# A change to a kernel

A Trainium2 kernel in raw Bass. Each change is traced through the code before it is run; then its result is given, and at the end why.

## The inputs

From the reference program:

~~~python
D_MODEL = 1024
BATCH = 1
SEQ = 512
DEPTH = 1
DEC_BATCH = 1
DEC_SEQ = 1024
PAST_LEN = 128
MIX_DIM = D_MODEL
POOL_WINDOWS = (2, 4, 8, 16)
N_POOL_GROUPS = len(POOL_WINDOWS)
POOL_DIM = MIX_DIM // 2
POOL_GROUP_DIM = POOL_DIM // N_POOL_GROUPS
N_HEADS = 8
QK_NOPE_DIM = 64
QK_ROPE_DIM = 32
V_HEAD_DIM = 64
ATTN_DIM = N_HEADS * V_HEAD_DIM
Q_LORA_RANK = 384
KV_LORA_RANK = 256
ROPE_THETA = 10000.0
Q_BLOCK = 128
IN_PROJ_DIM = POOL_DIM + Q_LORA_RANK + KV_LORA_RANK + QK_ROPE_DIM
N_EXPERTS = 16
CAPACITY_FACTOR = 2
FFN_HIDDEN = 512
LN_EPS = 1e-5
RMS_EPS = 1e-6
DEEPNORM_ALPHA = (2.0 * DEPTH) ** 0.25
DEEPNORM_BETA = (8.0 * DEPTH) ** -0.25
kernel_name = "hybrid_pool_mla_expert_choice_encoder"
_drawn_inputs = setup_inputs
def setup_inputs(seed: int = 0) -> dict:
    key = jax.random.key(seed)
    ks = jax.random.split(key, 24)
    f32 = jnp.float32
    L = DEPTH
    def nrm(k, shape, scale):
        return jax.random.normal(k, shape, f32) * scale
    return {
        "x_prompt": jax.random.normal(ks[0], (BATCH, SEQ, D_MODEL), f32),
        "x_sample": jax.random.normal(ks[1], (DEC_BATCH, DEC_SEQ, D_MODEL), f32),
        "ln_in_g": 1.0 + nrm(ks[2], (D_MODEL,), 0.02),
        "ln_in_b": nrm(ks[3], (D_MODEL,), 0.02),
        "w_in": nrm(ks[4], (L, D_MODEL, IN_PROJ_DIM), D_MODEL ** -0.5),
        "w_pool": nrm(ks[5], (L, N_POOL_GROUPS, POOL_GROUP_DIM, POOL_GROUP_DIM), POOL_GROUP_DIM ** -0.5),
        "pool_scale": 1.0 + nrm(ks[6], (L, POOL_DIM), 0.1),
        "q_norm_g": 1.0 + nrm(ks[7], (L, Q_LORA_RANK), 0.02),
        "w_uq": nrm(ks[8], (L, Q_LORA_RANK, N_HEADS * (QK_NOPE_DIM + QK_ROPE_DIM)), Q_LORA_RANK ** -0.5),
        "kv_norm_g": 1.0 + nrm(ks[9], (L, KV_LORA_RANK), 0.02),
        "w_ukv": nrm(ks[10], (L, KV_LORA_RANK, N_HEADS * (QK_NOPE_DIM + V_HEAD_DIM)), KV_LORA_RANK ** -0.5),
        "w_o": nrm(ks[11], (L, MIX_DIM, D_MODEL), MIX_DIM ** -0.5 * DEEPNORM_BETA),
        "ln1_g": 1.0 + nrm(ks[12], (L, D_MODEL), 0.02),
        "ln1_b": nrm(ks[13], (L, D_MODEL), 0.02),
        "w_router": nrm(ks[14], (L, D_MODEL, N_EXPERTS), D_MODEL ** -0.5),
        "w_gate": nrm(ks[15], (L, N_EXPERTS, D_MODEL, FFN_HIDDEN), D_MODEL ** -0.5),
        "w_up": nrm(ks[16], (L, N_EXPERTS, D_MODEL, FFN_HIDDEN), D_MODEL ** -0.5),
        "w_down": nrm(ks[17], (L, N_EXPERTS, FFN_HIDDEN, D_MODEL), FFN_HIDDEN ** -0.5 * DEEPNORM_BETA),
        "ln2_g": 1.0 + nrm(ks[18], (L, D_MODEL), 0.02),
        "ln2_b": nrm(ks[19], (L, D_MODEL), 0.02),
    }
def setup_inputs(seed=0):
    import zlib
    import numpy as np
    out = dict(_drawn_inputs(seed))
    spreads = {}
    factors = {'ln_in_b': 2.879,
     'q_norm_g': 8.0,
     'kv_norm_g': 8.0,
     'ln2_g': 24.351,
     'ln2_b': 23.88,
     'pool_scale': 4.472,
     'ln1_g': 2.677,
     'ln1_b': 3.73}
    for name, (base, spread) in spreads.items():
        noise = np.random.default_rng([zlib.crc32(name.encode()), seed]).standard_normal(out[name].shape)
        drawn = base * np.exp(spread * noise) if base else spread * noise
        out[name] = __import__('jax').numpy.asarray(drawn.astype(out[name].dtype))
    for name, factor in factors.items():
        out[name] = (out[name] * factor).astype(out[name].dtype)
    return out
~~~

## The kernel

This version passes the check below. Parts that the changes do not touch are left out, as marked.

~~~python
from contextlib import ExitStack
import concourse.bass as bass
from concourse import mybir
import numpy as np
F32, F32R, U32, I32 = mybir.dt.float32, mybir.dt.float32r, mybir.dt.uint32, mybir.dt.int32
ALU, ACT, AX = mybir.AluOpType, mybir.ActivationFunctionType, mybir.AxisListType
P = 128
D = 1024
S_SAMPLE, S_PROMPT = 1024, 512
T = S_SAMPLE + S_PROMPT
N_TILES = T // P
SAMPLE_TILES = S_SAMPLE // P
POOL_WINDOWS = (2, 4, 8, 16)
POOL_DIM, GROUP = 512, 128
N_HEADS, NOPE, ROPE, V_DIM = 8, 64, 32, 64
QK = NOPE + ROPE
Q_RANK, KV_RANK = 384, 256
# ... lines 18 to 24 left out
QT_, KVT_ = Q_RANK // P, KV_RANK // P
# ... lines 26 to 28 left out
    def sb(self, name, shape, dt=F32):
        return self.ctx.enter_context(self.nc.sbuf_tensor(name, shape, dt))
    def ps(self, name, shape=(P, 512)):
        return self.ctx.enter_context(self.nc.psum_tensor(name, list(shape), F32))
    def sem(self, name):
        self.sems.append(self.ctx.enter_context(self.nc.semaphore(name)))
        return self.sems[-1]
# ... lines 36 to 53 left out
def phase_project(nc, ident, dram):
    with ExitStack() as ctx:
        m = Scope(nc, ctx)
        x_in = m.sb("x_in", [P, 2, D])
        x0 = m.sb("x0", [P, 2, D])
# ... lines 59 to 77 left out
        qT, kvT = m.sb("qT", [P, QT_, 2 * P]), m.sb("kvT", [P, KVT_, 2 * P])
        kvT_hi, kvT_lo = m.sb("kvT_hi", [P, 2, KVT_, P], F32R), m.sb("kvT_lo", [P, 2, KVT_, P], F32R)
        krT = m.sb("krT", [P, 2 * P])
        uT = m.sb("uT", [P, 4, 2 * P])
# ... lines 82 to 104 left out
        N_BLOCKS = N_TILES // 2
        PAIRS = N_BLOCKS // 2
# ... lines 107 to 111 left out
        def _(sp):
# ... lines 113 to 139 left out
            def step(i, rows_of_tile, last=False):
                for b in range(2):
# ... lines 142 to 149 left out
                    cols = bass.ds(j * 2 * P, 2 * P)
# ... lines 151 to 262 left out
        def _(dve):
# ... lines 264 to 289 left out
            def scale_latents(j, s, position):
# ... lines 291 to 302 left out
                half = ROPE // 2
                both = k_rope[:, s, :].rearrange("p (d c) -> p d c", d=2)
# ... lines 305 to 438 left out
def phase_attention(nc, ident, dram):
    with ExitStack() as ctx:
        m = Scope(nc, ctx)
        BLK = 512
        PAIRS, BLOCKS, UNITS = N_HEADS // 2, 6, 12
        steps = [(b, [t]) if b % 3 < 2 else (b, [2 * t, 2 * t + 1])
                 for b in range(BLOCKS) for t in range(4 if b % 3 < 2 else 2)]
        STEPS, HALVES = len(steps), 2 * len(steps)
        first_step = [[b for b, _ in steps].index(b) for b in range(BLOCKS)]
        unit_of = [2 * b + tiles[0] // 2 for b, tiles in steps]
        last_step = [max(n for n in range(STEPS) if unit_of[n] == u) for u in range(UNITS)]
        V_STEP = 2
        def is_prompt(n):
            return steps[n][0] % 3 == 2
# ... lines 453 to 460 stand in the diff
        qn_hi, qn_lo = m.sb("qn_hi", [P, QT_, T], F32R), m.sb("qn_lo", [P, QT_, T], F32R)
        kvn_hi, kvn_lo = m.sb("kvn_hi", [P, KVT_, T], F32R), m.sb("kvn_lo", [P, KVT_, T], F32R)
        k_hi, k_lo = m.sb("k_hi", [P, 2, T], F32R), m.sb("k_lo", [P, 2, T], F32R)
        q_hi, q_lo = m.sb("q_hi", [P, 2, BLK], F32R), m.sb("q_lo", [P, 2, BLK], F32R)
        q_table, q_work, q_moved = m.sb("q_table", [P, S_SAMPLE]), m.sb("q_work", [P, BLK]), m.sb("q_moved", [ROPE, BLK])
        v_parts = m.sb("v_hi_lo", [P, N_TILES, 2, 2, V_DIM], F32R)
        v_raw = m.sb("v_raw", [P, N_TILES, 2, V_DIM])
        probs = m.sb("probs", [P, 2, S_SAMPLE])
# ... lines 469 to 480 stand in the diff
        u_in, sum_a, sum_b = m.sb("u_in", [P, W_MAX]), m.sb("window_a", [P, W_MAX]), m.sb("window_b", [P, W_MAX])
        inv_count = m.sb("inv_count", [P, S_SAMPLE])
        ps_s = [m.ps(f"ps_scores{s}", (P, 1024)) for s in range(2)]
        ps_t = [m.ps(f"ps_probsT{s}") for s in range(2)]
        ps_k = [ps_s[0][:, 0:BLK], ps_s[0][:, BLK:2 * BLK], ps_s[1][:, 0:BLK]]
        ps_q, ps_o = m.ps("ps_q"), m.ps("ps_o")
# ... lines 487 to 493 left out
        k_done, k_hi_done, k_lo_done = m.sem("b_k_done"), m.sem("b_k_hi_done"), m.sem("b_k_lo_done")
        q_done, q_rotated, q_shifted = m.sem("b_q_done"), m.sem("b_q_rotated"), m.sem("b_q_shifted")
# ... lines 496 to 503 stand in the diff
        PIECE = T // 2
        piece_raw = m.sb("piece_raw", [P, RING - 2, PIECE])
        pieces = [("kvT", kvn_hi, kvn_lo, k, c) for k in range(KVT_) for c in range(2)] \
            + [("krT", k_hi, k_lo, None, c) for c in range(2)] \
            + [("qT", qn_hi, qn_lo, k, c) for c in range(2) for k in range(QT_)]
# ... lines 509 to 512 left out
        def piece_views(n, part):
            _, hi, lo, k, c = pieces[n]
            buf = hi if part == "hi" else lo
            cols = slice(c * PIECE, (c + 1) * PIECE)
# ... lines 517 to 525 left out
        def _(sp):
# ... lines 527 to 529 left out
            def load_v(v_column):
                sp.dma_start(v_raw[:, :, :, :].rearrange("p t h v -> p t (h v)"), v_rows[:, :, bass.ds(v_column, 2 * V_DIM)]).then_inc(v_loaded, 16)
            def load_weights(q_column, head):
                sp.dma_start(wq_raw[:, :, :, :].rearrange("p t h c -> p t (h c)"),
                             w_q[:, :, bass.ds(q_column, 2 * QK)]).then_inc(wq_loaded, 16)
                for k in range(KVT_):
                    sp.dma_start(wk_raw[:, k, :, :], w_k[k][:, bass.ds(head, 2), 0:NOPE]).then_inc(wk_loaded, 16)
            load_weights(0, 0)
            for n, (name, _, _, k, c) in enumerate(pieces):
                if n >= RING:
                    sp.wait_ge(lat_lo_done, splits_before[n - RING + 1])
                cols = slice(c * PIECE, (c + 1) * PIECE)
                rows, n_rows = (slice(k * P, (k + 1) * P), P) if k is not None else (slice(0, 2 * ROPE), 2 * ROPE)
                sp.dma_start(raw_piece(n, n_rows), dram[name][rows, cols]).then_inc(lat_loaded[n % RING], 16)
# ... lines 544 to 546 left out
            def step(i, last=False):
                if not last:
                    at = [sp.snap((i + 1) * 2 * size) for size in (QK, 1, V_DIM)]
                    sp.wait_ge(v_lo_done, i + 1)
                    sp.wait_ge(w_lo_done, 2 * i + 2)
                    load_weights(*at[0:2])
                    load_v(at[2])
                for b in range(BLOCKS):
# ... lines 555 to 567 stand in the diff
            steps, loads = 1, 0
            pool.wait_ge(table_loaded, 16)
            for start, n in ((0, S_SAMPLE), (S_SAMPLE, S_PROMPT)):
                width = n + 2 * PAD
                if start:
                    pool.wait_ge(window_step, steps)
                    pool.memset(u_in[:, PAD + n:width], 0.0).then_inc(window_step, 1)
                    steps += 1
                for g, window in enumerate(POOL_WINDOWS):
                    pool.wait_ge(window_step, steps)
                    pool.wait_ge(d_stored, 16 * loads)
                    pool.dma_start(u_in[:, PAD:PAD + n], dram["uT"][g * GROUP:(g + 1) * GROUP, start:start + n]).then_inc(u_loaded, 16)
                    pool.dma_start(inv_count[:, 0:n], dram["inv_count"][g, start:start + n].partition_broadcast(P)).then_inc(count_loaded, 16)
# ... lines 581 to 584 left out
                    pool.tensor_tensor(dst[:, 1:width], u_in[:, 0:width - 1], u_in[:, 1:width], ALU.add).then_inc(window_step, 1)
                    steps += 1
                    reach, size = 1, 2
                    while size < window:
                        src, dst, other = dst, other, dst
                        half = size // 2
                        lo, hi = reach + half, width - (reach - 1) - half
                        pool.wait_ge(window_step, steps)
                        pool.tensor_tensor(dst[:, lo:hi], src[:, lo - half:hi - half], src[:, lo + half:hi + half], ALU.add).then_inc(window_step, 1)
# ... lines 594 to 596 left out
                    pool.wait_ge(window_step, steps)
                    pool.tensor_tensor(dst[:, body], dst[:, body], inv_count[:, 0:n], ALU.mult).then_inc(window_step, 1)
                    pool.wait_ge(window_step, steps + 1)
                    pool.tensor_tensor(dst[:, body], dst[:, body], u_in[:, body], ALU.subtract).then_inc(window_step, 1)
                    steps += 2
                    pool.wait_ge(window_step, steps)
                    pool.dma_start(dram["dT"][g * GROUP:(g + 1) * GROUP, start:start + n], dst[:, body]).then_inc(d_stored, 16)
            pool.wait_ge(d_stored, 16 * loads)
        @block.scalar
        def _(act):
            def round_weights(i):
                act.wait_ge(wk_loaded, 32 * (i + 1))
                act.wait_ge(k_done, 3 * i)
                act.activation(wk_hi[:, :, :], wk_raw[:, :, :, :].rearrange("p t h c -> p t (h c)"), ACT.Copy).then_inc(w_hi_done, 1)
                act.wait_ge(wq_widened, 4 * (i + 1))
                act.wait_ge(q_done, BLOCKS * i)
                act.activation(wq_hi[:, :, :, :], wq_wide[:, :, :, :], ACT.Copy).then_inc(w_hi_done, 1)
            round_weights(0)
            def round_pieces(first, after):
                for n in range(first, after):
                    act.wait_ge(lat_loaded[n % RING], 16 * (n // RING + 1))
                    for out, src, _ in piece_views(n, "hi"):
                        act.activation(out, src, ACT.Copy).then_inc(lat_hi_done, 1)
            def shift_rope(i, b):
                act.wait_ge(q_rotated, BLOCKS * i + b + 1)
                act.wait_ge(q_added, BLOCKS * i + b)
                act.activation(q_moved[:, :], q_work[ROPE:2 * ROPE, :], ACT.Copy).then_inc(q_shifted, 1)
            def round_q(i, b):
                act.wait_ge(q_added, BLOCKS * i + b + 1)
                if b != 0 or not isinstance(i, int) or i > 0:
                    act.wait_ge(s_done, STEPS * i + (first_step[b - 1] if b else first_step[-1] - STEPS))
                act.activation(q_hi[:, b % 2, :], q_work[:, :], ACT.Copy).then_inc(q_hi_done, 1)
            def round_probsT(i, n):
                unit = unit_of[n]
                for h in range(2):
                    act.wait_ge(o_done, UNITS * i + max(unit - 1, 0))
                    act.wait_ge(t_done, HALVES * i + 2 * n + h + 1)
                    act.activation(pT_hi[unit % 2][half_place(n, h)], ps_t[h][:, :].rearrange("p (k t) -> p k t", t=P),
                                   ACT.Copy).then_inc(t_hi_done, 1)
            def exponent(i, n):
                tiles = steps[n][1]
                act.wait_ge(t_done, HALVES * i + 2 * max(n - 1, 0))
                act.wait_ge(max_done, STEPS * i + n + 1)
                width = 2 * BLK // len(tiles)
                for x, t in enumerate(tiles):
                    last = act.activation(probs[:, n % 2, x * width:(x + 1) * width], ps_s[n % 2][:, x * width:(x + 1) * width],
                                          ACT.Exp, bias=neg_max[:, n % 2, x:x + 1], accum_out=row_sum[:, t:t + 1])
                last.then_inc(exp_done, 1)
# ... lines 645 to 651 stand in the diff
                    for head in range(2):
                        act.activation(k_hi[NOPE:P, head, blk * BLK:(blk + 1) * BLK],
                                       ps_k[blk][head * NOPE:(head + 1) * NOPE, :], ACT.Copy).then_inc(k_hi_done, 1)
            def round_v(i):
                act.wait_ge(v_loaded, 16 * (i + 1))
                act.wait_ge(o_done, UNITS * i)
                act.activation(v_parts[:, :, :, 0, :], v_raw[:, :, :, :], ACT.Copy).then_inc(v_hi_done, 1)
            def step(i, last=False):
                for n in range(STEPS):
                    for unit in finished_at(n):
                        copy_low(i, unit)
# ... lines 663 to 694 left out
        def _(dve):
            def widen_weights(i):
                dve.wait_ge(wq_loaded, 16 * (i + 1))
                dve.wait_ge(w_lo_done, 2 * i)
                half = ROPE // 2
# ... lines 700 to 715 left out
            def rotate(i, b):
                blk = b % 3
# ... lines 718 to 720 left out
                nc.vector.tensor_tensor(q_work[:, :], ps_q[:, :], q_table[:, position:position + BLK], ALU.mult).then_inc(q_rotated, 1)
            def add_rope(i, b):
                dve.wait_ge(q_shifted, BLOCKS * i + b + 1)
                nc.vector.tensor_tensor(q_work[0:ROPE, :], q_work[0:ROPE, :], q_moved[:, :], ALU.add).then_inc(q_added, 1)
# ... lines 725 to 727 left out
            def maximum(i, n):
                count = len(steps[n][1])
                dve.wait_ge(exp_done, STEPS * i + max(n - 1, 0))
                dve.wait_ge(s_done, STEPS * i + n + 1)
                nc.vector.tensor_reduce(neg_max[:, n % 2, 0:count], ps_s[n % 2][:, :].rearrange("p (x c) -> p x c", x=count),
                                        op=ALU.max, axis=AX.X, negate=True).then_inc(max_done, 1)
# ... lines 734 to 740 stand in the diff
                    nc.vector.tensor_tensor(pT_lo[unit % 2][at], ps_t[h][:, :].rearrange("p (k t) -> p k t", t=P),
                                            f32(pT_hi[unit % 2][at]), ALU.subtract).then_inc(t_lo_done, 1)
# ... lines 743 to 753 stand in the diff
                        dve.wait_ge(k_hi_done, 6 * i + 2 * blk + 2)
                        keep = (slice(NOPE, P), head, slice(blk * BLK, (blk + 1) * BLK))
                        nc.vector.tensor_tensor(k_lo[keep], ps_k[blk][head * NOPE:(head + 1) * NOPE, :], f32(k_hi[keep]),
# ... lines 757 to 802 left out
        def _(pe):
            def key_block(i, blk):
                if blk == 0:
                    pe.wait_ge(w_lo_done, 2 * i + 2)
                for k in range(KVT_):
                    cols = slice(blk * BLK, (blk + 1) * BLK)
# ... lines 809 to 811 left out
            def query_block(i, b):
                head, blk = b // 3, b % 3
# ... lines 814 to 817 left out
                for k in range(QT_):
                    cols = slice(blk * BLK, (blk + 1) * BLK)
# ... lines 820 to 822 left out
            def scores(i, n):
                b, tiles = steps[n]
# ... lines 825 to 827 left out
                pe.wait_ge(exp_done, STEPS * i + max(n - 1, 0))
                for x in range(2):
                    t, key = (tiles[x], S_SAMPLE) if is_prompt(n) else (tiles[0], x * BLK)
                    rows, cols = slice(t * P, (t + 1) * P), slice(key, key + BLK)
# ... lines 832 to 834 left out
            def transpose_probs(i, n):
                for h in range(2):
                    pe.wait_ge(exp_done, STEPS * i + n + 1)
                    pe.wait_ge(t_lo_done, HALVES * i + max(2 * n + h - 1, 0))
                    for k in range(4):
                        last = nc.tensor.transpose(ps_t[h][:, k * P:(k + 1) * P],
                                                   probs[:, n % 2, (4 * h + k) * P:(4 * h + k + 1) * P], ident[:, :])
                    last.then_inc(t_done, 1)
            def outputs(i, unit, part=0):
                head = unit // 6
                start, nk = (S_SAMPLE, S_PROMPT // P) if is_prompt(last_step[unit]) else (0, S_SAMPLE // P)
# ... lines 846 to 865 stand in the diff
            pe.wait_ge(lat_lo_done, splits_before[FIRST_QUERY_PIECES])
            query_block(0, 0)
            def step(i, last=False):
                for n in range(STEPS):
# ... lines 870 to 875 left out
                    if ahead and n == first_step[steps[n][0]]:
# ... lines 877 to 890 left out
class ExpertWeights:
    CHUNK, HALF, N_CHUNKS = 2048, FFN // 2, 6
# ... lines 893 to 895 left out
        self.dram = dram
# ... lines 897 to 901 left out
    def load(self, sp, e, c):
# ... lines 903 to 906 left out
        else:
            w = self.dram["w_gate" if c in self.GATE else "w_up"]
            cols = slice(c // 2 * self.HALF, (c // 2 + 1) * self.HALF)
            src = w[bass.ds(e, 1), :, cols].rearrange("e (k p) f -> p (e k) f", p=P)
            dst = self.raw[:, c, :].rearrange("p (k f) -> p k f", f=self.HALF)
        sp.dma_start(dst, src).then_inc(self.loaded[c], 16)
def phase_mix(nc, ident, dram, route, experts):
    with ExitStack() as ctx:
        m = Scope(nc, ctx)
        w_raw = experts.raw[:, :, :].rearrange("p c (h d) -> p (c h) d", d=D)
        w_hi = [experts.hi[k // 2][:, k % 2 * D:(k % 2 + 1) * D] for k in range(KD)]
# ... lines 918 to 924 stand in the diff
        stats, moments, rstd = m.sb("ln1_stats", [P, 2, 2, 6]), m.sb("ln1_moments", [P, 2, 2]), m.sb("ln1_rstd", [P, 2])
        half_neg, eps, carrier = m.sb("c_minus_half", [P, 1]), m.sb("c_eps", [P, 1]), m.sb("c_wait_carrier", [P, 1])
        x1T = m.sb("x1T", [P, KD, P])
# ... lines 928 to 930 left out
        SAMPLE_ROWS, PROMPT_ROWS, ROWS = slice(0, N_EXPERTS), slice(32, 32 + N_EXPERTS), 32 + N_EXPERTS
# ... lines 932 to 935 left out
        ps_mix = [m.ps(f"ps_mix{s}", (P, D)) for s in range(2)]
# ... lines 937 to 939 left out
        wp_scaled = m.sem("c_wp_scaled")
        d_loaded = [m.sem(f"c_d_loaded{s}") for s in range(2)]
        pool_done = m.sem("c_pool_done")
# ... lines 943 to 948 stand in the diff
        wo_done, summed, stats_part, stats_done = m.sem("c_wo_done"), m.sem("c_summed"), m.sem("c_stats_part"), m.sem("c_stats_done")
        eps_added, rstd_done, centred, scaled, x1_done = (m.sem("c_" + x) for x in ("eps_added", "rstd_done", "centred", "scaled", "x1_done"))
        acc_done = m.sem("c_acc_done")
# ... lines 952 to 963 left out
        def steps(eng, step):
# ... lines 965 to 969 left out
            for s in range(N_TILES - 2, N_TILES + 2):
                step(s)
        def has(s, lag):
            return not isinstance(s, int) or lag <= s < N_TILES + lag
        def rows_of(t):
            return PROMPT_ROWS if isinstance(t, int) and t >= SAMPLE_TILES else SAMPLE_ROWS
        @block.sync
        def _(sp):
            def load_mix(s, slot):
                cols = bass.ds(s * P, P)
# ... lines 980 to 985 stand in the diff
            sp.dma_start(pool_scale[:, :, :].rearrange("p g d -> p (g d)"),
                         dram["pool_scale"].partition_broadcast(P)).then_inc(consts_loaded, 16)
            load_mix(0, 0)
# ... lines 989 to 993 left out
            sp.dma_start(ln_g[:, :], dram["ln1_g"].partition_broadcast(P)).then_inc(ln_loaded, 16)
            sp.dma_start(ln_b[:, :], dram["ln1_b"].partition_broadcast(P)).then_inc(ln_loaded, 16)
            sp.dma_start(w_router[:, :, :], dram["w_router"].rearrange("(k p) e -> p k e", p=P)).then_inc(ln_loaded, 16)
            load_x0(1, 1)
            def step(s, slot=None):
# ... lines 999 to 1010 left out
                if has(s, 1):
                    t = s - 1
                    sp.wait_ge(x1_done, s)
                    sp.dma_start(dram["x1"][bass.ds(t * P, P), :], x1[:, 1 - slot, :]).then_inc(x1_stored[1 - slot], 16)
                    sp.wait_ge(acc_done, s)
                    sp.dma_start(dram["acc"][bass.ds(t * P, P), :], acc[:, 1 - slot, :]).then_inc(acc_stored[1 - slot], 16)
            steps(sp, step)
            for s in range(2):
                sp.wait_ge(x1_stored[s], 16 * N_TILES // 2)
                sp.wait_ge(acc_stored[s], 16 * N_TILES // 2)
        @block.gpsimd
        def _(pool):
# ... lines 1023 to 1030 left out
            def step(s, slot=None):
# ... lines 1032 to 1035 left out
                pool.tensor_tensor(rstd[:, slot:slot + 1], moments[:, slot, 1:2], eps[:, :], ALU.add).then_inc(eps_added, 1)
# ... lines 1037 to 1039 left out
                pool.tensor_tensor(x1[:, slot, :], x1[:, slot, :], ln_b[:, :], ALU.add).then_inc(x1_done, 1)
            steps(pool, step)
            for c in range(experts.EARLY):
                pool.wait_ge(experts.hi_done, c + 1)
                pool.tensor_tensor(experts.lo[c][:, :], experts.raw[:, c, :], f32(experts.hi[c][:, :]), ALU.subtract).then_inc(experts.lo_done, 1)
# ... lines 1045 to 1051 stand in the diff
            def round_pool(s, slot):
                act.wait_ge(pool_done, s + 1)
                act.activation(mix_hi[:, slot, 0:4, :], ps_t[0][:, :].rearrange("p (k t) -> p k t", t=P), ACT.Copy).then_inc(pool_hi_done, 1)
            round_attention(0, 0)
            for n, k in enumerate(K_ORDER):
                act.wait_ge(w_loaded[n], 16)
                act.activation(w_hi[k], w_raw[:, n, :], ACT.Copy).then_inc(w_hi_done, 1)
                if n == 1:
                    round_pool(0, 0)
            def step(s, slot=None):
                slot = s % 2 if slot is None else slot
                if has(s, 2):
                    act.wait_ge(logits_done, s - 1)
                    act.activation(logitsT[:, :], ps_r[0:N_EXPERTS, 0:P], ACT.Copy).then_inc(logits_copied, 1)
# ... lines 1066 to 1068 left out
                if has(s, 1):
                    if not isinstance(s, int) or s >= 3:
                        act.wait_ge(acc_stored[1 - slot], 16 * ((s - 1) // 2) if isinstance(s, int) else 8 * (s - 1 - (1 - slot)))
                    act.wait_ge(x1_done, s)
                    act.activation(acc[:, 1 - slot, :], x1[:, 1 - slot, :], ACT.Copy, scale=ALPHA).then_inc(acc_done, 1)
# ... lines 1074 to 1077 left out
                if has(s, 1):
                    for h in range(2):
# ... lines 1080 to 1082 left out
                        act.activation(x1T[:, 4 * h:4 * h + 4, :], ps_t[h][:, :].rearrange("p (k t) -> p k t", t=P),
                                       ACT.Copy).then_inc(t_copied, 1)
            steps(act, step)
            act.wait_ge(wo_done, N_TILES)
            for c in range(experts.EARLY):
                act.wait_ge(experts.loaded[c], 16)
# ... lines 1089 to 1094 stand in the diff
                                        ALU.subtract).then_inc(mix_lo_done, 1)
            def rest_pool(s, slot):
                dve.wait_ge(pool_hi_done, s + 1)
                nc.vector.tensor_tensor(mix_lo[:, slot, 0:4, :], ps_t[0][:, :].rearrange("p (k t) -> p k t", t=P),
# ... lines 1099 to 1107 stand in the diff
            dve.wait_ge(ln_loaded, 48)
            dve.wait_ge(filled, 6)
            now, buffer, n_steps = affT, 0, 0
# ... lines 1111 to 1134 left out
            def step(s, slot=None):
# ... lines 1136 to 1144 left out
                if has(s, 2):
                    dve.wait_ge(r_exp_done, s - 1)
                    nc.vector.reciprocal(e_inv[:, :], e_sum[:, :]).then_inc(r_inv_done, 1)
                    dve.wait_ge(r_inv_done, s - 1)
                    dve.wait_ge(aff_turned, s - 2)
                    nc.vector.tensor_scalar(affinity[:, rows_of(s - 2)], e_logits[:, :], e_inv[:, :], None, ALU.mult).then_inc(r_aff_done, 1)
                if has(s, 0):
                    if not isinstance(s, int) or s >= 2:
                        dve.wait_ge(t_done, 2 * (s - 1))
                        dve.wait_ge(acc_done, s - 1)
                        dve.wait_ge(x1_stored[slot], 16 * (s // 2) if isinstance(s, int) else 8 * (s - slot))
                    dve.wait_ge(x0_loaded[slot], 16 * (s // 2 + 1) if isinstance(s, int) else 8 * (s - slot) + 16)
                    dve.wait_ge(wo_done, s + 1)
                    nc.vector.scalar_tensor_tensor(out=x1[:, slot, :], in0=x0[:, slot, :], scalar=ALPHA, in1=ps_mix[slot][:, :],
                                                   op0=ALU.mult, op1=ALU.add).then_inc(summed, 1)
# ... lines 1160 to 1169 left out
                    nc.vector.tensor_scalar(x1[:, slot, :], x1[:, slot, :], moments[:, slot, 0:1], rstd[:, slot:slot + 1],
                                            ALU.subtract, ALU.mult).then_inc(centred, 1)
                    dve.wait_ge(centred, s + 1)
                    nc.vector.tensor_tensor(x1[:, slot, :], x1[:, slot, :], ln_g[:, :], ALU.mult).then_inc(scaled, 1)
                if has(s, 2):
                    dve.wait_ge(aff_turned, s - 1)
                    if rows_of(s - 2) == SAMPLE_ROWS:
                        to = affT[:, bass.ds((s - 2) * P, P)]
                    else:
# ... lines 1179 to 1184 stand in the diff
            both = slice(0, ROWS)
            dve.wait_ge(aff_copied, N_TILES)
            for r in range(JOIN, ROUNDS - 1):
                topk_round(r, both, S_SAMPLE, replace=(both, S_SAMPLE))
            topk_round(ROUNDS - 1, both, S_SAMPLE, replace=(PROMPT_ROWS, S_PROMPT))
            for r in ALONE:
                topk_round(r, PROMPT_ROWS, S_PROMPT, replace=(None, None) if r == ALONE[-1] else (PROMPT_ROWS, S_PROMPT))
            n, found, again = n_steps, slice(FIRST_COLUMN, CAP_SAMPLE), slice(0, CAP_PROMPT)
# ... lines 1193 to 1197 left out
            nc.vector.tensor_scalar(index_f[PROMPT_ROWS, found], index_f[PROMPT_ROWS, found], float(S_SAMPLE), None, ALU.add).then_inc(topk_step, 1)
# ... lines 1199 to 1206 left out
        def _(pe):
            def pool_product(s, slot):
                pe.wait_ge(d_loaded[slot], 16 * ((s - slot) // 2 + 1) if isinstance(s, int) else 8 * (s - slot) + 16)
# ... lines 1210 to 1212 left out
            def output_slices(s, slot, order):
                for n in order:
# ... lines 1215 to 1217 left out
                    for h in range(2):
                        cols = slice(h * 512, (h + 1) * 512)
# ... lines 1220 to 1224 left out
            def step(s, slot=None):
# ... lines 1226 to 1247 left out
                if has(s, 2):
                    nc.tensor.transpose(ps_a[:, 0:N_EXPERTS], logitsT[:, :], ident[0:N_EXPERTS, 0:N_EXPERTS]).then_inc(logits_turned, 1)
# ... lines 1250 to 1264 left out
                if has(s, 2):
                    pe.wait_ge(r_aff_done, s - 1)
                    rows = slice(0, rows_of(s - 2).stop)
                    nc.tensor.transpose(ps_a[rows, P:2 * P], affinity[:, rows], ident[:, :]).then_inc(aff_turned, 1)
# ... lines 1269 to 1273 left out
class OutputNorm:
# ... lines 1275 to 1277 left out
        self.nc, self.dram = nc, dram
# ... lines 1279 to 1289 left out
    def load(self, sp, i, b):
        sp.dma_start(self.a[b], self.dram["acc"][bass.ds((self.SLOTS * i + b) * P, P), :]).then_inc(self.loaded[b], 16)
    def load_constants(self, sp):
        sp.dma_start(self.ln_g, self.dram["ln2_g"].partition_broadcast(P)).then_inc(self.g_loaded, 16)
        sp.dma_start(self.ln_b, self.dram["ln2_b"].partition_broadcast(P)).then_inc(self.b_loaded, 16)
    def load_and_store(self, sp):
        def step(i, dst, first_row, last=False):
# ... lines 1297 to 1318 left out
        def step(i, last=False):
# ... lines 1320 to 1331 left out
    def centre(self, act):
        with act.Fori(0, self.TURNS) as i:
            for b in range(self.SLOTS):
                t = self.SLOTS * i + b
                at = slice(b, b + 1)
# ... lines 1337 to 1354 left out
        def step(i, last=False):
# ... lines 1356 to 1368 left out
def phase_experts(nc, ident, dram, route, experts):
    with ExitStack() as ctx:
# ... lines 1371 to 1374 left out
        CHUNK, HALF, N_CHUNKS = experts.CHUNK, experts.HALF, experts.N_CHUNKS
# ... lines 1376 to 1533 left out
        def _(dve):
# ... lines 1535 to 1551 left out
            def step(e, last=False):
                for f in range(FT):
# ... lines 1554 to 1562 left out
                    nc.vector.tensor_tensor(u[:, f % 2, :], ps_u[:, 0:N], u2[:, f % 2, :], ALU.add).then_inc(u_added, 1)
                    dve.wait_ge(silu_done, 4 * e + f + 1)
                    dve.wait_ge(u_added, 4 * e + f + 1)
                    nc.vector.tensor_tensor(h[:, f % 2, :], sg[:, f % 2, :], u[:, f % 2, :], ALU.mult).then_inc(h_done, 1)
# ... lines 1567 to 1574 left out
                nc.vector.scalar_tensor_tensor(out=y_p[:, :], in0=ps_yp[0:CP, :], scalar=gate_now[1][0:CP, :], in1=y_p_rest[:, :],
                                               op0=ALU.mult, op1=ALU.add).then_inc(yp_scaled, 1)
# ... lines 1577 to 1581 left out
        def _(pe):
# ... lines 1583 to 1593 left out
            def gate_or_up(ps, chunk, f, done):
                for k in range(KD):
                    at = slice(k * HALF + f % 2 * P, k * HALF + (f % 2 + 1) * P)
# ... lines 1597 to 1612 left out
            def down(e, last_expert=False):
                pe.wait_ge(ys_scaled, e)
                hi = slice(0, CS)
                for f in range(FT):
# ... lines 1617 to 1619 left out
                    for half in range(2):
                        cols = slice(half * 512, (half + 1) * 512)
# ... lines 1622 to 1627 left out
                for f in range(FT):
                    for half in range(2):
                        cols = slice(half * 512, (half + 1) * 512)
# ... lines 1631 to 1644 left out
def constants():
    inv = (1.0 / (np.float32(10000.0) ** (np.arange(0, ROPE, 2, dtype=np.float32) / np.float32(ROPE)))).astype(np.float32)
# ... lines 1647 to 1662 left out
INPUTS = {
    "x_sample": (S_SAMPLE, D), "x_prompt": (S_PROMPT, D), "ln_in_g": (D,), "ln_in_b": (D,),
    "w_in": (D, IN_DIM), "w_pool": (4, GROUP, GROUP), "pool_scale": (POOL_DIM,), "q_norm_g": (Q_RANK,),
    "w_uq": (Q_RANK, N_HEADS * QK), "kv_norm_g": (KV_RANK,), "w_ukv": (KV_RANK, N_HEADS * (NOPE + V_DIM)),
    "w_o": (D, D), "ln1_g": (D,), "ln1_b": (D,), "w_router": (D, N_EXPERTS),
    "w_gate": (N_EXPERTS, D, FFN), "w_up": (N_EXPERTS, D, FFN), "w_down": (N_EXPERTS, FFN, D),
# ... lines 1669 to 1675 stand in the diff
    dram = {}
    for name, shape in INPUTS.items():
        dram[name] = nc.dram_tensor("in_" + name, shape, F32, kind="ExternalInput").ap()
    for name, a in constants().items():
        dram[name] = nc.dram_tensor("in_" + name, a.shape, F32, kind="ExternalInput").ap()
    for name, shape in SCRATCH.items():
        dram[name] = nc.dram_tensor("scratch_" + name, shape, F32).ap()
    dram["y_prompt"] = nc.dram_tensor("y_prompt", (S_PROMPT, D), F32, kind="ExternalOutput").ap()
    dram["y_sample"] = nc.dram_tensor("y_sample", (S_SAMPLE, D), F32, kind="ExternalOutput").ap()
    with ExitStack() as ctx:
        m = Scope(nc, ctx)
        ident = m.sb("ident", [P, P])
        ident_zero = m.sem("ident_zero")
        with nc.Block() as block:
            @block.gpsimd
            def _(pool):
                pool.memset(ident[:, :], 0.0).then_inc(ident_zero, 1)
# ... lines 1693 to 1716 left out
~~~

## The check

Each version is built for the chip and then run in the instruction-level simulator with its race detector on. The run must end, and the outputs must be finite and agree with the reference within bounds. A version can fail by a data race, a semaphore race, a deadlock, NaN or inf, wrong values, a read of memory that it has not written, or a refusal by the build. The simulator fills memory that was never written with NaN and refuses most reads of bytes that still belong to an earlier tile.

## Change 1, to the kernel above

~~~diff
--- before.py
+++ after.py
@@ -453,8 +453,13 @@
         SPLIT = (0, 1, 2, 6, 7, 8)
         def output_parts(n):
             return [(u, part) for u in range(UNITS) for part in range(2 if u in SPLIT else 1) if last_step[u] + 2 + part == n]
+        def o_cols(unit):
+            return slice(unit % 2 * 2 * P, (unit % 2 + 1) * 2 * P)
         def finished_at(n):
             return [u for u in range(UNITS) if last_step[u] + (4 if u in SPLIT else 3) == n]
+        def tile_of(n):
+            b, tiles = steps[n]
+            return slice(b % 3 * 4 + tiles[0], b % 3 * 4 + tiles[-1] + 1)
         def half_place(n, h):
             k, x = (0, h) if is_prompt(n) else (4 * h, steps[n][1][0] % 2)
             return slice(None), slice(k, k + 4), slice(x * P, (x + 1) * P)
@@ -469,12 +474,12 @@
         pT_hi = [m.sb(f"pT_hi{s}", [P, 8, 2 * P], F32R) for s in range(2)]
         pT_lo = [m.sb(f"pT_lo{s}", [P, 8, 2 * P], F32R) for s in range(2)]
         neg_max = m.sb("neg_max", [P, 2, 2])
-        row_sum, inv_sum = m.sb("row_sum", [P, 4]), m.sb("inv_sum", [P, 4])
+        row_sum, inv_sum = m.sb("row_sum", [P, 4]), m.sb("inv_sum", [P, 2, N_TILES])
         wq_raw, wq_wide = m.sb("wq_raw", [P, QT_, 2, QK]), m.sb("wq_wide", [P, QT_, 2, P])
         wq_hi, wq_lo = m.sb("wq_hi", [P, QT_, 2, P], F32R), m.sb("wq_lo", [P, QT_, 2, P], F32R)
         wk_raw = m.sb("wk_raw", [P, KVT_, 2, NOPE])
         wk_hi, wk_lo = m.sb("wk_hi", [P, KVT_, P], F32R), m.sb("wk_lo", [P, KVT_, P], F32R)
-        o_low, o_sum = m.sb("o_low", [V_DIM, 2 * P]), m.sb("o_sum", [V_DIM, 2 * P])
+        o_low = m.sb("o_low", [V_DIM, 2 * P])
         o_out = m.sb("o_out", [V_DIM, 2, BLK])
         PAD = max(POOL_WINDOWS) // 2
         W_MAX = S_SAMPLE + 2 * PAD
@@ -496,8 +501,9 @@
         q_added, q_hi_done, q_lo_done = m.sem("b_q_added"), m.sem("b_q_hi_done"), m.sem("b_q_lo_done")
         s_done, max_done, exp_done = m.sem("b_s_done"), m.sem("b_max_done"), m.sem("b_exp_done")
         t_done, t_hi_done, t_lo_done = m.sem("b_t_done"), m.sem("b_t_hi_done"), m.sem("b_t_lo_done")
-        o_done, inv_done, o_low_copied, o_added, o_scaled = (
-            m.sem("b_" + x) for x in ("o_done", "inv_done", "o_low_copied", "o_added", "o_scaled"))
+        o_done, inv_done, o_low_copied, o_added = (
+            m.sem("b_" + x) for x in ("o_done", "inv_done", "o_low_copied", "o_added"))
+        inv_stored = [m.sem(f"b_inv_stored{h}") for h in range(2)]
         o_stored = [m.sem(f"b_o_stored{s}") for s in range(2)]
         u_loaded, count_loaded = m.sem("b_u_loaded"), m.sem("b_count_loaded")
         window_step, d_stored = m.sem("b_window_step"), m.sem("b_d_stored")
@@ -555,13 +561,19 @@
                     head, blk = b // 3, b % 3
                     first = POOL_DIM + (2 * i + head) * V_DIM
                     rows = bass.ds(first if last else sp.snap(first), V_DIM)
-                    sp.wait_ge(o_scaled, UNITS * i + 2 * b + 2)
+                    sp.wait_ge(o_added, UNITS * i + 2 * b + 2)
                     sp.dma_start(dram["mixT"][rows, blk * BLK:(blk + 1) * BLK], o_out[:, b % 2, :]).then_inc(o_stored[b % 2], 16)
+                    if blk == 2:
+                        sp.wait_ge(inv_done, STEPS * i + last_step[2 * b + 1] + 1)
+                        of_head = dram["inv"][bass.ds(2 * i + head if last else sp.snap(2 * i + head), 1), :]
+                        with nc.allow_non_contiguous_dma("a float per row, once a head"):
+                            sp.dma_start(of_head.rearrange("h (t p) -> p (h t)", p=P), inv_sum[:, head, :]).then_inc(inv_stored[head], 16)
             with sp.Fori(0, PAIRS - 1) as i:
                 step(i)
             step(PAIRS - 1, last=True)
             for s in range(2):
                 sp.wait_ge(o_stored[s], 16 * 3 * PAIRS)
+                sp.wait_ge(inv_stored[s], 16 * PAIRS)
         @block.gpsimd
         def _(pool):
             pool.memset(u_in[:, :], 0.0).then_inc(window_step, 1)
@@ -645,7 +657,7 @@
             def copy_low(i, unit):
                 act.wait_ge(o_done, UNITS * i + unit + 1)
                 act.wait_ge(o_added, UNITS * i + unit)
-                act.activation(o_low[:, :], ps_o[V_DIM:P, 0:2 * P], ACT.Copy).then_inc(o_low_copied, 1)
+                act.activation(o_low[:, :], ps_o[V_DIM:P, o_cols(unit)], ACT.Copy).then_inc(o_low_copied, 1)
             def round_keys(i, blocks=range(3)):
                 for blk in blocks:
                     act.wait_ge(k_done, 3 * i + blk + 1)
@@ -734,7 +746,9 @@
             def rest_probsT(i, n):
                 unit, tiles = unit_of[n], slice(steps[n][1][0], steps[n][1][-1] + 1)
                 dve.wait_ge(exp_done, STEPS * i + n + 1)
-                nc.vector.reciprocal(inv_sum[:, tiles], row_sum[:, tiles]).then_inc(inv_done, 1)
+                if n in (0, first_step[3]):
+                    dve.wait_ge(inv_stored[n > 0], 16 * i)
+                nc.vector.reciprocal(inv_sum[:, steps[n][0] // 3, tile_of(n)], row_sum[:, tiles]).then_inc(inv_done, 1)
                 for h in range(2):
                     dve.wait_ge(t_hi_done, HALVES * i + 2 * n + h + 1)
                     at = half_place(n, h)
@@ -743,11 +757,8 @@
             def divide(i, unit):
                 b = unit // 2
                 dve.wait_ge(o_low_copied, UNITS * i + unit + 1)
-                nc.vector.tensor_tensor(o_sum[:, :], ps_o[0:V_DIM, 0:2 * P], o_low[:, :], ALU.add).then_inc(o_added, 1)
                 dve.wait_ge(o_stored[b % 2], 16 * (3 * i + b // 2))
-                dve.wait_ge(o_added, UNITS * i + unit + 1)
-                nc.vector.tensor_tensor(o_out[:, b % 2, (unit % 2) * 2 * P:(unit % 2 + 1) * 2 * P], o_sum[:, :],
-                                        ps_o[0:V_DIM, 2 * P:4 * P], ALU.mult).then_inc(o_scaled, 1)
+                nc.vector.tensor_tensor(o_out[:, b % 2, o_cols(unit)], ps_o[0:V_DIM, o_cols(unit)], o_low[:, :], ALU.add).then_inc(o_added, 1)
             def rest_keys(i, blocks=range(3)):
                 for blk in blocks:
                     for head in range(2):
@@ -846,20 +857,14 @@
                 if unit == 0:
                     pe.wait_ge(v_lo_done, i + 1)
                 pe.wait_ge(t_lo_done, HALVES * i + 2 * last_step[unit] + 2)
-                pe.wait_ge(o_scaled, UNITS * i + unit)
+                pe.wait_ge(o_added, UNITS * i + max(unit - 1, 0))
                 parts = 2 if unit in SPLIT else 1
                 for k in range(part * nk // parts, (part + 1) * nk // parts):
                     both = v_parts[:, start // P + k, head, :, :].rearrange("p a v -> p (a v)")
-                    nc.tensor.matmul(ps_o[:, 0:2 * P], both, pT_hi[unit % 2][:, k, :], start=k == 0, stop=False)
-                    nc.tensor.matmul(ps_o[:, 0:2 * P], both, pT_lo[unit % 2][:, k, :], start=False, stop=k == nk - 1)
-                if part < parts - 1:
-                    return
-                pe.wait_ge(inv_done, STEPS * i + last_step[unit] + 1)
-                for x in range(2):
-                    at = unit % 2 * 2 + x
-                    last = nc.tensor.matmul(ps_o[0:V_DIM, (2 + x) * P:(3 + x) * P], inv_sum[:, at:at + 1].to_broadcast([P, V_DIM]),
-                                            ident[:, :], start=True, stop=True)
-                last.then_inc(o_done, 1)
+                    nc.tensor.matmul(ps_o[:, o_cols(unit)], both, pT_hi[unit % 2][:, k, :], start=k == 0, stop=False)
+                    last = nc.tensor.matmul(ps_o[:, o_cols(unit)], both, pT_lo[unit % 2][:, k, :], start=False, stop=k == nk - 1)
+                if part == parts - 1:
+                    last.then_inc(o_done, 1)
             pe.wait_ge(lat_lo_done, splits_before[2 * KVT_])
             for blk in range(3):
                 key_block(0, blk)
@@ -918,7 +923,7 @@
         w_lo = [experts.lo[k // 2][:, k % 2 * D:(k % 2 + 1) * D] for k in range(KD)]
         w_pool, pool_scale = m.sb("w_pool", [P, 4, P]), m.sb("pool_scale_all", [P, 4, P])
         d = m.sb("d", [P, 2, 4, P])
-        mix_raw = m.sb("mix_raw", [P, 2, 4, P])
+        mix_raw, inv_rows = m.sb("mix_raw", [P, 2, 4, P]), m.sb("inv_rows", [P, 2, 4, P])
         mix_hi, mix_lo = m.sb("mix_hi", [P, 2, KD, P], F32R), m.sb("mix_lo", [P, 2, KD, P], F32R)
         x0, x1, acc = m.sb("x0_again", [P, 2, D]), m.sb("x1", [P, 2, D]), m.sb("acc_out", [P, 2, D])
         ln_g, ln_b = m.sb("ln1_g_all", [P, D]), m.sb("ln1_b_all", [P, D])
@@ -943,6 +948,7 @@
         w_loaded = [m.sem(f"c_w_loaded{k}") for k in range(KD)]
         w_hi_done, w_lo_done = m.sem("c_w_hi_done"), m.sem("c_w_lo_done")
         mix_loaded = [m.sem(f"c_mix_loaded{s}") for s in range(2)]
+        inv_loaded, mix_scaled = [m.sem(f"c_inv_loaded{s}") for s in range(2)], m.sem("c_mix_scaled")
         mix_hi_done, mix_lo_done = m.sem("c_mix_hi_done"), m.sem("c_mix_lo_done")
         pool_hi_done, pool_lo_done = m.sem("c_pool_hi_done"), m.sem("c_pool_lo_done")
         x0_loaded = [m.sem(f"c_x0_loaded{s}") for s in range(2)]
@@ -980,6 +986,10 @@
                 by_slice = lambda name: dram[name].rearrange("(k p) t -> p k t", p=P)
                 sp.dma_start(d[:, slot, :, :], by_slice("dT")[:, :, cols]).then_inc(d_loaded[slot], 16)
                 sp.dma_start(mix_raw[:, slot, :, :], by_slice("mixT")[:, 4:8, cols]).then_inc(mix_loaded[slot], 16)
+                for half in range(2):
+                    of_heads = dram["inv"].rearrange("(k h) t -> h k t", h=2)[half, :, cols]
+                    sp.dma_start(inv_rows[half * V_DIM:(half + 1) * V_DIM, slot, :, :],
+                                 of_heads.partition_broadcast(V_DIM)).then_inc(inv_loaded[slot], 16)
             def load_x0(s, slot):
                 sp.dma_start(x0[:, slot, :], dram["x0"][bass.ds(s * P, P), :]).then_inc(x0_loaded[slot], 16)
             sp.dma_start(w_pool[:, :, :], dram["w_pool"].rearrange("g c d -> c g d")).then_inc(consts_loaded, 16)
@@ -1045,7 +1055,7 @@
         @block.scalar
         def _(act):
             def round_attention(s, slot):
-                act.wait_ge(mix_loaded[slot], 16 * ((s - slot) // 2 + 1) if isinstance(s, int) else 8 * (s - slot) + 16)
+                act.wait_ge(mix_scaled, s + 1)
                 if not isinstance(s, int) or s >= 2:
                     act.wait_ge(wo_done, s - 1)
                 act.activation(mix_hi[:, slot, 4:8, :], mix_raw[:, slot, :, :], ACT.Copy).then_inc(mix_hi_done, 1)
@@ -1089,6 +1099,10 @@
                 act.activation(experts.hi[c][:, :], experts.raw[:, c, :], ACT.Copy).then_inc(experts.hi_done, 1)
         @block.vector
         def _(dve):
+            def scale_attention(s, slot):
+                dve.wait_ge(mix_loaded[slot], 16 * ((s - slot) // 2 + 1) if isinstance(s, int) else 8 * (s - slot) + 16)
+                dve.wait_ge(inv_loaded[slot], 32 * ((s - slot) // 2 + 1) if isinstance(s, int) else 16 * (s - slot) + 32)
+                nc.vector.tensor_tensor(mix_raw[:, slot, :, :], mix_raw[:, slot, :, :], inv_rows[:, slot, :, :], ALU.mult).then_inc(mix_scaled, 1)
             def rest_attention(s, slot):
                 dve.wait_ge(mix_hi_done, s + 1)
                 nc.vector.tensor_tensor(mix_lo[:, slot, 4:8, :], mix_raw[:, slot, :, :], f32(mix_hi[:, slot, 4:8, :]),
@@ -1099,9 +1113,12 @@
                                         f32(mix_hi[:, slot, 0:4, :]), ALU.subtract).then_inc(pool_lo_done, 1)
             dve.wait_ge(consts_loaded, 32)
             nc.vector.tensor_tensor(w_pool[:, :, :], w_pool[:, :, :], pool_scale[:, :, :], ALU.mult).then_inc(wp_scaled, 1)
+            scale_attention(0, 0)
             rest_attention(0, 0)
             for n, k in enumerate(K_ORDER):
                 dve.wait_ge(w_hi_done, n + 1)
+                if n == 4:
+                    scale_attention(1, 1)
                 nc.vector.tensor_tensor(w_lo[k], w_raw[:, n, :], f32(w_hi[k]), ALU.subtract).then_inc(w_lo_done, 1)
                 if n == 1:
                     rest_pool(0, 0)
@@ -1179,6 +1196,8 @@
                         at = (s - 2 - SAMPLE_TILES) * P
                         to = left[(JOIN - 1) % 2][PROMPT_ROWS, at:at + P]
                     nc.vector.tensor_copy(to, ps_a[rows_of(s - 2), P:2 * P]).then_inc(aff_copied, 1)
+                if not isinstance(s, int) or s + 2 < N_TILES:
+                    scale_attention(s + 2, slot)
                 early_topk(s, 1)
             steps(dve, step)
             assert next(sample_rounds, None) is None
@@ -1669,7 +1688,7 @@
     "ln2_g": (D,), "ln2_b": (D,),
 }
 SCRATCH = {
-    "x0": (T, D), "uT": (POOL_DIM, T), "qT": (Q_RANK, T), "kvT": (KV_RANK, T), "krT": (P, T), "v": (T, 512), "dT": (POOL_DIM, T),
+    "x0": (T, D), "uT": (POOL_DIM, T), "qT": (Q_RANK, T), "kvT": (KV_RANK, T), "krT": (P, T), "v": (T, 512), "inv": (N_HEADS, T), "dT": (POOL_DIM, T),
     "mixT": (D, T), "x1": (T, D), "acc": (T, D),
 }
 def build(nc, phases="ABCD"):
~~~

### Trace

1. The diff in order.
 - Helpers: `o_cols(unit)` gives columns 0:256 or 256:512 by parity, and `tile_of(n)` gives a tile range in 0..11.
 - SBUF: `inv_sum` becomes [P,2,12] and `o_sum` goes.
 - Semaphores: `o_scaled` goes and `inv_stored[2]` comes.
 - SP: it waits on `o_added` and stores `inv_sum[:, head, :]` to DRAM `inv` when blk is 2. The end waits include `inv_stored`.
 - ACT: `copy_low` reads `ps_o[V_DIM:P, o_cols(unit)]`.
 - DVE: `rest_probsT` writes the larger `inv_sum` behind `inv_stored`, and `divide` is one add into `o_out`.
 - PE: `outputs` writes `ps_o[:, o_cols(unit)]`, waits `o_added` at `max(unit - 1, 0)`, and the broadcast matmuls go.
 - Phase C: `inv_rows`, `inv_loaded`, `mix_scaled`, two loads per tile, and `scale_attention` in the prologue and in each step.
 - Scratch: `"inv": (N_HEADS, T)`.

2. Schedule by hand. `steps` has four entries for blocks 0, 1, 3, 4 and two for blocks 2, 5, so STEPS = 20 and `first_step` = 0, 4, 8, 10, 14, 18. `last_step` for units 0..11 is 1, 3, 5, 7, 8, 9, 11, 13, 15, 17, 18, 19. Output parts: unit 0 at 3 and 4, unit 1 at 5 and 6, unit 2 at 7 and 8, unit 3 at 9, unit 4 at 10, unit 5 at 11, unit 6 at 13 and 14, up to unit 9 at 19. `finished_at`: unit 0 at 5, unit 1 at 7, unit 2 at 9, unit 3 at 10, unit 4 at 11. The copy of unit u-1 therefore has the same step number as the first part of unit u wherever the units are adjacent.

3. Do two accumulation groups stand open at once in the bank? Unit 0 ends at part 4 before unit 1 starts at 5. The start of unit 1 clears the bits of the whole bank but not the data (the Trainium skill, PSUM page), and unit 0 needs no further accumulation. Unit 2 restarts its own half with `start=k == 0`. No sum is lost.

4. Are the bytes of one half reused too early? Unit 2 writes 0:256, last used by unit 0. PE waits `o_added` at max(2-1,0) = 1, which is the DVE add of unit 0. That add itself waited `o_low_copied` >= 1, so both readers of the half are finished. At i = 1, unit 0 waits for 12, although unit 11 of the previous pair is in the other half; unit 10 needed 11. Unit 1 waits 12 as well, and its half was unit 11's, the twelfth add. Byte reuse is covered.

5. Is the bank shared in time? `m.ps` defaults to [P,512] fp32, 2 KiB, so `ps_o` is one bank and both halves are in it. The old wait `pe.wait_ge(o_scaled, UNITS * i + unit)` held unit u back until the readers of unit u-1 had finished. The new wait for unit 1 is `o_added >= 0`, true at once. What else holds unit 1? `t_lo_done >= 2*3+2` = 8, the DVE residual of step 3.
 Against it: `copy_low(0)` waits `o_done >= 1` and `o_added >= 0`, reading ps_o[64:128, 0:256]; then `divide(0)` waits `o_low_copied >= 1`, reading ps_o[0:64, 0:256]. `o_done` = 1 comes from the last matmul of unit 0, immediately ahead of unit 1's group among the uses of `ps_o`. Neither read raises `t_lo_done` for step 3, and neither is waited on by unit 1. PE writes all 128 partitions, so every quadrant is shared with a reader.

6. Could the omitted step bodies order these accesses anyway? ACT's step begins with `for unit in finished_at(n): copy_low(i, unit)`. At step 5 the copy of unit 0 comes first, while the residual for step 3 may already have been made one step before. A wait of PE on `exp_done` for step 5 could follow the ACT copy, but `divide(0)` is a DVE instruction after that copy. The call order inside the DVE and PE steps is left out. In the printed functions no wait of unit 1 names `o_added` of unit 0. The lowered wait is useful only if unit 1 may start before that add.

7. Is disjointness of columns enough? The PSUM page states that TensorE writing and ScalarE or VectorE reading one bank and quadrant together collide, disjoint columns included, with an error and mostly wrong read data. The finding is an unordered same-bank pair: unit 1's matmuls against `copy_low(0)` and `divide(0)`. The printed `rest_keys` waits `k_hi_done` at `6 * i + 2 * blk + 2` even for head 0, so both ACT reads of a bank end before the DVE read; that spacing exceeds what the data alone needs.

8. Remaining places in attention. Does the inverse slot get overwritten before its store? Head 0 is rewritten at n = 0 after `inv_stored[0] >= 16*i`; head 1 at n = 10 = `first_step[3]` after `inv_stored[1] >= 16*i`. SP stores head 0 after `inv_done` >= 20i + 10 (last_step[5] = 9) and head 1 after 20i + 20. Steps 0..9 fill tiles 0..11: step 0 gives tile 0, step 7 tile 7, step 8 tiles 8:10, step 9 tiles 10:12. All twelve columns are written before each store.

9. Can the new waits deadlock? At i = 1, n = 0, DVE needs head 0's first store, which needs adds up to unit 5 (6 adds) and `inv_done` 10, all well before. At n = 10, head 1's store needs the twelve adds of the previous pair, the last of them unit 11's. That precedes step 10. No cycle is printed.

10. Operands of `divide`: one PSUM input on partitions 0:64, SBUF `o_low` on 0:64, fp32 output `o_out[:, b%2, o_cols]`. One PSUM tensor input is legal. `o_out` reuse keeps its `o_stored` wait, now placed before the add; b = 2 waits 16*(3i+1), the store of b = 0. SP needs 2b+2 adds, both halves. This closes.

11. Values in phase C. Head 2k + half sits at mixT rows 512 + 128k + 64*half. `"(k h) t -> h k t"` with h=2 gives `inv[2k+half, cols]` into partitions 64*half.. of `inv_rows`. Scaling after the weighted sum is the same product per row, and attention uses three blocks in the same 512-column order. Consistent.

12. Phase C counts. `inv_loaded[slot]` rises 32 per tile; s = 0 waits 32, s = 3 waits 32*((3-1)/2+1) = 64, and the dynamic form 16*(s-slot)+32 gives 64 too. `mix_scaled` >= s+1 precedes ACT rounding, and DVE's residual follows `mix_hi_done`, so it also follows scaling. Scales run 0, 1, then s+2 for s = 0..9, up to 11. The reload guard of `load_mix` is in omitted lines; whichever wait covers rounding of `mix_raw` also covers the earlier read of `inv_rows`.

13. DRAM `inv` is written in phase B, and SP ends on `inv_stored[s] >= 16 * PAIRS` = 64, one store per head per pair. Space: `inv_rows` adds 4096 bytes per partition in phase C, whose total cannot be formed; attention shrinks by 1024 - 80 bytes.

14. Weighing. Numbers, stores and phase C hold. The one fault is PE writing a half of the `ps_o` bank while ACT and DVE read the other half, because the wait fell from `unit` to `max(unit - 1, 0)`. It depends on the omitted call order and on bank-level checking, so it is likely, not certain. The forecast is a bank conflict reported as a race, met first between units 0 and 1 of the first pair.

Verdict before the run: it fails with a data race (chance of passing: 37 in 100).

### Result

The version failed with a data race.

~~~text
PsumBankConflict: PSUM bank conflict (core 0): Activation READ(ps_o) and the earlier PE WRITE(ps_o) both use PSUM bank 7, partitions 64-95, and nothing orders them: the earlier instruction is PE instruction #1535 and engine Activation is only synchronized with PE instructions through #1515.
Prior Instruction I-4272 :  PE Matmult out=[dt.float32@ps_o_set+256:[[512, 128], [1, 256]]] in=[dt.float32r@pT_lo1_set+512:[[2048, 128], [1, 256]], dt.float32r@v_hi_lo_set+512:[[3072, 128], [1, 128]]] start_tensor_calc=False stop_tensor_calc=False tile_size=(128, 128) tile_position=(0, 0) 
Current Instruction I-2607 : ACT Activation wait:S[b_o_added]>=R[Activation_tmp_2526] out=[dt.float32@o_low_set:[[256, 64], [1, 256]]] in=[dt.float32@ps_o_set+32768:[[512, 64], [1, 256]], 0, 1, 0] func=ActivationFunctionType.Copy  update:S[b_o_low_copied]++1
~~~

## Why change 1 failed

Another version passed the same check. Against the failing version:

~~~diff
--- before.py
+++ after.py
@@ -657,7 +657,7 @@
             def copy_low(i, unit):
                 act.wait_ge(o_done, UNITS * i + unit + 1)
                 act.wait_ge(o_added, UNITS * i + unit)
-                act.activation(o_low[:, :], ps_o[V_DIM:P, o_cols(unit)], ACT.Copy).then_inc(o_low_copied, 1)
+                act.activation(o_low[:, :], ps_o[V_DIM:P, 0:2 * P], ACT.Copy).then_inc(o_low_copied, 1)
             def round_keys(i, blocks=range(3)):
                 for blk in blocks:
                     act.wait_ge(k_done, 3 * i + blk + 1)
@@ -758,7 +758,7 @@
                 b = unit // 2
                 dve.wait_ge(o_low_copied, UNITS * i + unit + 1)
                 dve.wait_ge(o_stored[b % 2], 16 * (3 * i + b // 2))
-                nc.vector.tensor_tensor(o_out[:, b % 2, o_cols(unit)], ps_o[0:V_DIM, o_cols(unit)], o_low[:, :], ALU.add).then_inc(o_added, 1)
+                nc.vector.tensor_tensor(o_out[:, b % 2, o_cols(unit)], ps_o[0:V_DIM, 0:2 * P], o_low[:, :], ALU.add).then_inc(o_added, 1)
             def rest_keys(i, blocks=range(3)):
                 for blk in blocks:
                     for head in range(2):
@@ -857,12 +857,12 @@
                 if unit == 0:
                     pe.wait_ge(v_lo_done, i + 1)
                 pe.wait_ge(t_lo_done, HALVES * i + 2 * last_step[unit] + 2)
-                pe.wait_ge(o_added, UNITS * i + max(unit - 1, 0))
+                pe.wait_ge(o_added, UNITS * i + unit)
                 parts = 2 if unit in SPLIT else 1
                 for k in range(part * nk // parts, (part + 1) * nk // parts):
                     both = v_parts[:, start // P + k, head, :, :].rearrange("p a v -> p (a v)")
-                    nc.tensor.matmul(ps_o[:, o_cols(unit)], both, pT_hi[unit % 2][:, k, :], start=k == 0, stop=False)
-                    last = nc.tensor.matmul(ps_o[:, o_cols(unit)], both, pT_lo[unit % 2][:, k, :], start=False, stop=k == nk - 1)
+                    nc.tensor.matmul(ps_o[:, 0:2 * P], both, pT_hi[unit % 2][:, k, :], start=k == 0, stop=False)
+                    last = nc.tensor.matmul(ps_o[:, 0:2 * P], both, pT_lo[unit % 2][:, k, :], start=False, stop=k == nk - 1)
                 if part == parts - 1:
                     last.then_inc(o_done, 1)
             pe.wait_ge(lat_lo_done, splits_before[2 * KVT_])
~~~

`ps_o` is one [P, 512] fp32 bank. The change puts odd units at columns 256:512 and relaxes the PE wait from `UNITS * i + unit` on `o_scaled` to `pe.wait_ge(o_added, UNITS * i + max(unit - 1, 0))`. Unit 1 thus no longer waits for unit 0's add, and so not for the `copy_low` before it.

In the message the PE write is at +256 with `pT_lo1` at +512 (k = 2, 256 columns each) and `v_hi_lo` at +512 (tile 2, head 0): unit 1 or 3. ACT reads from +32768 = 64 × 512, partition 64, columns 0:256: an even unit. The pair is likely units 0 and 1. ACT's `o_done` wait covers the earlier unit's last matmul, likely the #1515 of the message, while the write is #1535. The columns are disjoint; bank 7 and partitions 64-95 are shared.

The rule comes from the message and the Trainium skill's PSUM page: engines must be ordered by bank and quadrant. The passing kernel's wait on the previous unit's `o_scaled` protected this bank. The repair's `pe.wait_ge(o_added, UNITS * i + unit)` cures the race; returning to `0:2 * P` only drops the unused alternation. By that page a chip would be harmed whenever the accesses overlap: an error, and mostly wrong read data.

The trace in hindsight. Steps 5 and 7 decided it: one bank, and a wait for unit 1 that is met at once. Step 2 is false where it says the copy of unit u-1 "has the same step number as the first part of unit u wherever the units are adjacent": the copy of unit 5 is at step 9 + 3 = 12, and unit 6 starts at 11 + 2 = 13. Steps 6 and 14 leaned on the left-out step bodies; the message settles that they give no order for the pair it reports, and that disjoint columns do not excuse it. The reload guard of `load_mix`, open in step 12, lies in left-out lines, but the passing version keeps all of phase C and passes.

To carry over. When a PSUM accumulator is double-buffered in two column halves of one bank and the writer's wait is relaxed by one unit, check that the readers of the other half are still ordered with the writer by bank and quadrant, since byte disjointness is not enough.
